# A change to a kernel

A Trainium2 kernel in raw Bass. Each change is traced through the code before it is run; then its result is given, and at the end why.

## The inputs

From the reference program:

~~~python
D_MODEL = 1024
BATCH = 1
SEQ = 512
DEPTH = 2
CHUNK = 64
Q_BLOCK = 128
HEAD_DIM = 64
ROPE_THETA = 10000.0
EPS = 1e-6
A_HEADS = 8
A_LAT = 128
IDX_HEADS = 4
IDX_DIM = 64
TOPK_MAX = 256
B_HEADS = 4
B_VDIM = 2 * HEAD_DIM
C_GROUPS = 8
C_WIDTH = C_GROUPS * HEAD_DIM
SGU_BLOCK = 128
D_WIDTH = 512
CONV_W = 31
D_FF = 2816
PLE_DIM = 256
EVEN_SIZES = (A_HEADS * HEAD_DIM, HEAD_DIM, A_LAT, IDX_HEADS * IDX_DIM, IDX_DIM, IDX_HEADS,
              B_HEADS * 2 * HEAD_DIM, B_HEADS * 2 * HEAD_DIM, B_HEADS * B_VDIM)
EVEN_IN = sum(EVEN_SIZES)
EVEN_OUT = A_HEADS * HEAD_DIM + B_HEADS * B_VDIM
ODD_IN = 2 * C_WIDTH + 2 * D_WIDTH
ODD_OUT = C_WIDTH + D_WIDTH
N_EVEN = (DEPTH + 1) // 2
N_ODD = DEPTH // 2
_first_inputs = first_inputs
_narrow_inputs = first_inputs
EXPAND = 2
D_INNER = EXPAND * D_MODEL
N_MEM = 256
NEG = -1e30
BIG = 1e30
POOL_WINDOWS = (2, 4, 8, 16)
POOL_WIDTH = 3 * D_INNER // 8
POOL_GROUP = POOL_WIDTH // len(POOL_WINDOWS)
RET_HEADS = 4
def setup_inputs(seed=0):
    out = dict(first_inputs(seed))
    for name, value in second_inputs(seed + 1).items():
        if name != "x":
            out[name + "_2"] = value
    return out
def setup_inputs(seed=0):
    import zlib
    import numpy as np
    out = dict(_drawn_inputs(seed))
    spreads = {}
    factors = {'ple_g': 3.066,
     'mem_2': 8.0,
     'norm_g_2': 8.0,
     'mem_norm_g_2': 8.0,
     'rel_bias_2': 200.0,
     'ev_w_in_2': 8.0,
     'ev_pool_w_2': 8.0,
     'ev_pool_scale_2': 8.0,
     'ev_w_mem_kv_2': 8.0,
     'ev_w_out_2': 8.0,
     'od_w_in_2': 8.0,
     'od_cmp_pe_2': 8.0,
     'od_cmp_w1_2': 8.0,
     'od_cmp_b1_2': 168.401,
     'od_cmp_w2_2': 8.0,
     'od_w_mem_kv_2': 8.0,
     'od_w_out_2': 8.0}
    for name, (base, spread) in spreads.items():
        noise = np.random.default_rng([zlib.crc32(name.encode()), seed]).standard_normal(out[name].shape)
        drawn = base * np.exp(spread * noise) if base else spread * noise
        out[name] = __import__('jax').numpy.asarray(drawn.astype(out[name].dtype))
    for name, factor in factors.items():
        out[name] = (out[name] * factor).astype(out[name].dtype)
    return out
~~~

## The kernel

This version passes the check below. Parts that the changes do not touch are left out, as marked.

~~~python
from contextlib import ExitStack
import numpy as np
import concourse.bass as bass
from concourse import mybir
from concourse.alu_op_type import AluOpType as ALU
F32 = mybir.dt.float32
F32R = mybir.dt.float32r
I32 = mybir.dt.int32
ACT = mybir.ActivationFunctionType
AX = mybir.AxisListType
P = 128
SEQ = 512
TT = SEQ // P
D = 1024
KT = D // P
DFF = 2816
FT = DFF // P
EPS = 1e-6
BIG = 1e30
RING = 3
SPLIT = 3
SLAB = 1024
NMEM = 256
POOL_W = (2, 4, 8, 16)
RET_H, RET_DV = 4, 192
# ... lines 26 to 31 stand in the diff
OVERFLOW = (3.4028235e38 / 128) ** 0.5 * SHRINK
def t5_bucket(rel):
    n = np.maximum(rel, 0)
    nf = np.maximum(n, 1).astype(np.float32)
    large = 16 + (np.log(nf / np.float32(16)) / np.float32(np.log(8.0)) * np.float32(16)).astype(np.int32)
    return np.where(n < 16, n, np.minimum(large, 31))
def constant_pack():
# ... lines 39 to 43 left out
    out["ones"] = np.ones((P, P), f)
# ... lines 45 to 102 left out
def stream_plan():
    plan = []
    for l in range(2):
        for n in ("ffn1", "mix", "ffn2"):
            if n == "mix":
# ... lines 108 to 110 left out
                else:
                    plan += [("od_f", "od_w_in", 0, "cols", OD_F), ("od_t", "od_w_in", 0, "tcols", OD_T),
                             ("od_out", "od_w_out", 0, "rows", tiles(0, KT))]
                continue
            plan += [(f"{n}_up{l}", (f"{n}_wg", f"{n}_wu"), l, "pair", tiles(0, FT)),
# ... lines 116 to 142 left out
NSLAB = _at
def lay_stream(inputs):
# ... lines 145 to 152 left out
    for stage, name, layer, kind, t in PLAN:
        at, _ = STREAM_AT[stage]
        if kind == "pair":
# ... lines 156 to 191 left out
        at, n = VEC_AT[name]
# ... lines 193 to 197 left out
    at = VEC_AT["conv_w"][0]
    out[:, at:at + 124] = inputs["d_conv_w"][0].reshape(31, 4, P).transpose(2, 1, 0).reshape(P, 124)
    at = VEC_AT["lams"][0]
    for j, arr in enumerate(("b_lam_q1", "b_lam_k1", "b_lam_q2", "b_lam_k2")):
        out[0:64, at + j] = inputs[arr][0]
    at = VEC_AT["cmp_b1"][0]
    out[:, at:at + 4] = inputs["od_cmp_b1_2"][0].reshape(4, P).T
    at = VEC_AT["cmp_pe"][0]
# ... lines 206 to 209 left out
        self.handle, self.base = handle, 0
    def at(self, n):
        return self.base + n
    def advance(self, n):
        self.base += n
class Core:
    def __init__(self, nc, ctx, dram):
# ... lines 217 to 220 left out
        self.w_hi = sb("w_hi", [P, SPLIT, SLAB], F32R)
        self.w_lo = sb("w_lo", [P, SPLIT, SLAB], F32R)
# ... lines 223 to 227 left out
        self.inv = sb("inv", [P, SEQ])
        self.cst = sb("cst", [P, CONST_N])
        self.vec = sb("vec", [P, VEC_TOTAL])
        self.arena_n = (nc.sbuf_top - nc.sbuf_base) // 4 - 8
        self.arena = sb("arena", [P, self.arena_n])
        self.ps = ctx.enter_context(nc.psum_tensor("ps", [P, 8, SEQ], F32))
# ... lines 234 to 240 stand in the diff
        self.stored = Signal(ctx.enter_context(nc.semaphore("stored")))
        self.cmp_loaded = [Signal(ctx.enter_context(nc.semaphore(f"cmp_loaded{i}"))) for i in range(2)]
        self.loaded = self.highs = self.lows = 0
        self.slab_end = []
        self.early = []
        self.late = []
    def c(self, name):
        a, n = CONST_AT[name]
        return self.cst[:, a:a + n]
# ... lines 250 to 252 left out
    def at(self, off, *shape):
        n = int(np.prod(shape))
        assert off + n <= self.arena_n, (off, shape, self.arena_n)
        a = self.arena[:, off:off + n]
        if len(shape) == 2:
            a = a.rearrange("p (a b) -> p a b", b=shape[1])
        elif len(shape) == 3:
            a = a.rearrange("p (a b c) -> p a b c", b=shape[1], c=shape[2])
        return a
    def vlink(self, ins):
        s = self.s["vec_chain"]
        ins.then_inc(s.handle, 1)
        s.advance(1)
        self.nc.vector.wait_ge(s.handle, s.base)
# ... lines 267 to 276 left out
    def slabs_end(self, signal, values):
        self.slab_end += [(signal.handle, v) for v in values]
    def slabs_upto(self, sp, upto):
        while self.loaded < min(NSLAB, upto):
            n = self.loaded
            if n >= RING:
                sp.wait_ge(self.s["split_done"].handle, n - RING + 1)
            sp.dma_start(self.ring[:, n % RING, :], self.dram["stream"][n]).then_inc(self.slab_loaded[n % RING], 16)
            self.loaded += 1
    def stream(self, sp):
        for dst, src in self.early:
            sp.dma_start(dst, src).then_inc(self.aux.handle, 16)
        self.aux.advance(16 * len(self.early))
        self.slabs_upto(sp, len(self.slab_end) + SPLIT + RING)
        for dst, src, signal in self.late:
            sp.dma_start(dst, src).then_inc(signal.handle, 16)
# ... lines 293 to 295 left out
    def high(self, act, upto):
        while self.highs < min(NSLAB, upto):
            n = self.highs
            act.wait_ge(self.slab_loaded[n % RING], 16 * (n // RING + 1))
            if n >= SPLIT:
                act.wait_ge(*self.slab_end[n - SPLIT])
            self.nc.scalar.copy(self.w_hi[:, n % SPLIT, :],
                                self.ring[:, n % RING, :]).then_inc(self.s["high_done"].handle, 1)
# ... lines 304 to 311 stand in the diff
                                         self.w_hi[:, n % SPLIT, :].bitcast(F32),
                                         ALU.subtract).then_inc(self.s["split_done"].handle, 1)
            self.lows += 1
    def slab(self, pe, n, *shape):
        pe.wait_ge(self.s["split_done"].handle, n + 1)
        parts = self.w_hi[:, n % SPLIT, :], self.w_lo[:, n % SPLIT, :]
# ... lines 318 to 323 left out
def start(k, cos, sin):
# ... lines 325 to 330 left out
    with nc.Block() as block:
# ... lines 332 to 335 left out
        def _(pool):
            k.low(pool)
        @block.scalar
        def _(act):
            k.all_high(act)
    square = MeanSquare(k, k.h)
# ... lines 342 to 347 stand in the diff
            for j in range(2):
                act.wait_ge(product.handle, product.at(j + 1))
                nc.scalar.copy(frev[0:NSA_H, j * SEQ:(j + 1) * SEQ], k.ps[0:NSA_H, 1 + j, :]).then_inc(copied.handle, 1)
        @block.tensor
        def _(pe):
            square.pe(pe)
            pe.wait_ge(negated.handle, negated.at(1))
            for j in range(2):
                nc.tensor.matmul(k.ps[0:NSA_H, 1 + j, :], tab[0:33, :], hot[0:33, j * SEQ:(j + 1) * SEQ], start=True,
                                 stop=True).then_inc(product.handle, 1)
        @block.vector
        def _(dve):
            nc.vector.tensor_scalar(tab[0:32, :], tab[0:32, :], -1.0, None, ALU.mult)
            nc.vector.memset(tab[32:33, :], BIG).then_inc(negated.handle, 1)
            square.dve(dve)
        @block.sync
        def _(sp):
            sp.wait_ge(copied.handle, copied.at(2))
            sp.dma_start(k.dram["frev"], frev[0:NSA_H, :]).then_inc(k.stored.handle, 16)
            sp.wait_ge(k.stored.handle, k.stored.at(16))
    negated.advance(1)
    product.advance(2)
    copied.advance(2)
    k.stored.advance(16)
    return rotary
class MeanSquare:
# ... lines 374 to 411 stand in the diff
    def __init__(self, k, src, gain, n=SEQ, inv=None):
        self.k, self.src, self.gain, self.n = k, src, gain, n
        self.inv = k.inv[:, 0:n] if inv is None else inv
        self.raw = k.at(k.arena_n - 1024, 2, SEQ)
        self.raws, self.his, self.ready = k.s["raw_done"], k.s["hi_done"], k.s["x_ready"]
    def act(self, act):
        k, n = self.k, self.n
        for c in range(KT):
            act.wait_ge(self.raws.handle, self.raws.at(c + 1))
            k.nc.scalar.copy(k.x_hi[:, c, 0:n], self.raw[:, c % 2, 0:n]).then_inc(self.his.handle, 1)
    def dve(self, dve):
        k, n = self.k, self.n
        def low(c):
            dve.wait_ge(self.his.handle, self.his.at(c + 1))
            k.nc.vector.tensor_tensor(k.x_lo[:, c, 0:n], self.raw[:, c % 2, 0:n], k.x_hi[:, c, 0:n].bitcast(F32),
                                      ALU.subtract).then_inc(self.ready.handle, 1)
            dve.wait_ge(self.ready.handle, self.ready.at(c + 1))
        for c in range(KT):
            k.nc.vector.scalar_tensor_tensor(self.raw[:, c % 2, 0:n], self.src[:, c, 0:n], k.v(self.gain, c),
                                             self.inv, ALU.mult, ALU.mult).then_inc(self.raws.handle, 1)
            if c >= 1:
                low(c - 1)
        low(KT - 1)
    def first_two(self, pe, slabs, widths, done):
        k, n = self.k, self.n
        for c in range(KT):
            pe.wait_ge(self.ready.handle, self.ready.at(c + 1))
            for m, ((hi, lo), w) in enumerate(zip(slabs, widths)):
                ins = k.product(k.ps[0:w, m, 0:n], (hi[:, c, 0:w], lo[:, c, 0:w]),
                                (k.x_hi[:, c, 0:n], k.x_lo[:, c, 0:n]), c == 0, c == KT - 1)
                if c == KT - 1:
                    ins.then_inc(done[m].handle, 1)
    def close(self):
        for g in (self.raws, self.his, self.ready):
            g.advance(KT)
def dense_f(k, stage, widths, evacuate, n=SEQ, norm=None, meanwhile=None):
    nc, s = k.nc, k.s
    first, slabs = STREAM_AT[stage]
    done, read = s["product_done"], s["evacuated"]
    assert slabs == len(widths)
    k.slabs_end(done, [done.at(m + 1) for m in range(slabs)])
    with nc.Block() as block:
        @block.sync
        def _(sp):
            k.stream(sp)
        @block.gpsimd
        def _(pool):
            k.low(pool)
        @block.tensor
        def _(pe):
            if norm:
                norm.first_two(pe, [k.slab(pe, first + m, P) for m in range(2)], widths, (done, done))
            for m in range(2 if norm else 0, slabs):
                w = widths[m]
                hi, lo = k.slab(pe, first + m, P)
                if m >= 8:
                    pe.wait_ge(read.handle, read.at(m - 7))
                for c in range(KT):
                    ins = k.product(k.ps[0:w, m % 8, 0:n], (hi[:, c, 0:w], lo[:, c, 0:w]),
                                    (k.x_hi[:, c, 0:n], k.x_lo[:, c, 0:n]), c == 0, c == KT - 1)
                ins.then_inc(done.handle, 1)
        @block.scalar
        def _(act):
            if norm:
                norm.act(act)
            for m, w in enumerate(widths):
                k.high(act, first + m + SPLIT)
                act.wait_ge(done.handle, done.at(m + 1))
                k.high(act, first + m + 1 + SPLIT)
                evacuate(m, k.ps[0:w, m % 8, 0:n]).then_inc(read.handle, 1)
        @block.vector
        def _(dve):
            if norm:
                norm.dve(dve)
            if meanwhile:
                meanwhile(dve, read)
    if norm:
        norm.close()
    done.advance(slabs)
    read.advance(slabs)
def dense_t(k, stage, widths, evacuate, tts=TT, meanwhile=None):
    nc, s = k.nc, k.s
    first, slabs = STREAM_AT[stage]
    part, done, read = s["pe_step"], s["product_done"], s["evacuated"]
# ... lines 496 to 499 left out
    with nc.Block() as block:
# ... lines 501 to 504 left out
        def _(pool):
            k.low(pool)
        @block.tensor
        def _(pe):
            for j in range(len(widths)):
                for half in range(2):
                    hi, lo = k.slab(pe, first + 2 * j + half, 256)
                    for t in range(tts):
                        u = j * tts + t
                        if u >= 8 and half == 0:
                            pe.wait_ge(read.handle, read.at(u - 7))
# ... lines 516 to 525 left out
        def _(act):
            for j, w in enumerate(widths):
                for t in range(tts):
                    u = j * tts + t
                    k.high(act, first + 2 * j + 1 + SPLIT)
                    act.wait_ge(done.handle, done.at(u + 1))
                    if t == tts - 1:
                        k.high(act, first + 2 * j + 2 + SPLIT)
                    evacuate(j, t, k.ps[:, u % 8, 0:w]).then_inc(read.handle, 1)
            k.all_high(act)
        if meanwhile:
            block.vector(meanwhile)
    part.advance(len(widths))
    done.advance(tts * len(widths))
    read.advance(tts * len(widths))
def dense_gated(k, stage, widths, func, finish, scratch, norm=None, square=None):
    nc, s = k.nc, k.s
    first, slabs = STREAM_AT[stage]
    done, gate, read = s["product_done"], s["act_step"], s["evacuated"]
    buf = k.at(scratch, 4, SEQ)
    n = len(widths)
    free = k.s["h_written"] if square else read
    k.slabs_end(done, [done.at(m + 1) for m in range(n)])
    with nc.Block() as block:
        @block.sync
        def _(sp):
# ... lines 552 to 558 stand in the diff
                norm.first_two(pe, [k.slab(pe, first + m, P) for m in range(2)], widths, (done, done))
            for m in range(2 if norm else 0, n):
                w = widths[m]
                hi, lo = k.slab(pe, first + m, P)
                if m >= 8:
                    pe.wait_ge(gate.handle, gate.at(m - 7))
# ... lines 565 to 568 left out
            if square:
                square.pe(pe)
        @block.scalar
        def _(act):
            if norm:
                norm.act(act)
            for m, w in enumerate(widths):
                k.high(act, first + m + SPLIT)
                act.wait_ge(done.handle, done.at(m + 1))
                k.high(act, first + m + 1 + SPLIT)
# ... lines 579 to 581 left out
            if square:
                square.act(act)
        @block.vector
        def _(dve):
            if norm:
                norm.dve(dve)
            for m, w in enumerate(widths):
                dve.wait_ge(gate.handle, gate.at(m + 1))
                ins = finish(m, buf[0:w, m % 4, :])
                ins.then_inc((k.s["h_written"] if square else read).handle, 1)
            if square:
                square.dve(dve)
    if norm:
        norm.close()
    for g in (done, gate) + (() if square else (read,)):
        g.advance(n)
class Rows:
    def __init__(self, k, stage, x, heights, evacuate, square=None, bank=0):
        self.k, self.x, self.heights, self.evacuate, self.square = k, x, heights, evacuate, square
        self.first, slabs = STREAM_AT[stage]
        self.n, self.bank = len(heights), bank
        assert slabs == self.n
        self.part, self.done, self.his, self.los = (k.s[n] for n in ("row_part", "row_done", "row_high", "row_low"))
        k.slabs_end(self.part, [self.part.at(j + 1) for j in range(self.n - 1)])
        k.slabs_end(self.done, [self.done.at(KT)])
        if square:
            square.bank = bank
    def act(self, act, tile_ready=None):
        k = self.k
        for i, w in enumerate(self.heights):
            if i >= 2:
                k.high(act, self.first + i - 2 + SPLIT)
# ... lines 614 to 617 left out
        if self.square:
            k.high(act, self.first + self.n - 1 + SPLIT)
            self.square.act(act)
        k.all_high(act)
    def pe(self, pe, bank_free=None):
        k = self.k
        for i, w in enumerate(self.heights):
            hi, lo = k.slab(pe, self.first + i, P)
            pe.wait_ge(self.los.handle, self.los.at(i + 1))
            for m in range(KT):
                b = (self.bank + m) % 8
# ... lines 629 to 636 left out
        if self.square:
            self.square.pe(pe)
    def dve(self, dve):
# ... lines 640 to 644 left out
        for m in range(KT):
            dve.wait_ge(self.done.handle, self.done.at(m + 1))
            ins = self.evacuate(m, k.ps[:, (self.bank + m) % 8, :])
            if self.square:
                ins.then_inc(k.s["h_written"].handle, 1)
        if self.square:
            self.square.dve(dve)
# ... lines 652 to 654 left out
        self.los.advance(self.n)
    def alone(self):
        k = self.k
        with k.nc.Block() as block:
            @block.sync
            def _(sp):
# ... lines 661 to 667 stand in the diff
def rows_add(k, stage, x, heights, scale, bank=0):
    return Rows(k, stage, x, heights,
                lambda m, ps: k.nc.vector.scalar_tensor_tensor(k.h[:, m, :], ps, scale, k.h[:, m, :], ALU.mult, ALU.add),
                MeanSquare(k, k.h, written=True), bank)
def ffn(k, name, layer, rotary=None):
    nc, s = k.nc, k.s
    hidden = k.at(0, FT, SEQ)
    norm = Normalise(k, k.h, f"{name}_g{layer}")
    first, slabs = STREAM_AT[f"{name}_up{layer}"]
    part, done, gate, read = s["pe_step"], s["product_done"], s["act_step"], s["evacuated"]
    for f in range(FT):
        k.slabs_end(part, [part.at(f + 1)])
        k.slabs_end(done, [done.at(f + 1)])
    down = rows_add(k, f"{name}_down{layer}", hidden, [P] * FT, 0.5, bank=(2 * FT) % 8)
    with nc.Block() as block:
        @block.sync
        def _(sp):
# ... lines 685 to 691 stand in the diff
            for f in range(1, FT):
                if f >= 4:
                    pe.wait_ge(read.handle, read.at(f - 3))
                for j, finished in enumerate((part, done)):
                    hi, lo = k.slab(pe, first + 2 * f + j, P)
                    for c in range(KT):
# ... lines 698 to 700 left out
            def bank_free(pe, b):
                last = max(f for f in range(FT) if b in ((2 * f) % 8, (2 * f + 1) % 8))
                pe.wait_ge(read.handle, read.at(last + 1))
            down.pe(pe, bank_free)
        @block.scalar
        def _(act):
            norm.act(act)
            for f in range(FT):
                k.high(act, first + 2 * f + SPLIT)
                act.wait_ge(part.handle, part.at(f + 1))
                nc.scalar.activation(hidden[:, f, :], k.ps[:, (2 * f) % 8, :], ACT.Silu).then_inc(gate.handle, 1)
                k.high(act, first + 2 * f + 1 + SPLIT)
                if rotary and f == 3:
                    rotary.act(act)
            down.act(act, lambda act, i: act.wait_ge(read.handle, read.at(i + 1)))
        @block.vector
        def _(dve):
            norm.dve(dve)
            if rotary:
                rotary.dve(dve)
            for f in range(FT):
                dve.wait_ge(gate.handle, gate.at(f + 1))
                dve.wait_ge(done.handle, done.at(f + 1))
                nc.vector.tensor_tensor(hidden[:, f, :], hidden[:, f, :], k.ps[:, (2 * f + 1) % 8, :],
                                        ALU.mult).then_inc(read.handle, 1)
            down.dve(dve)
    norm.close()
    for g in (part, done, gate, read):
        g.advance(FT)
def ple(k, layer):
# ... lines 731 to 734 left out
    def finish(m, gate):
        k.vlink(nc.vector.tensor_tensor(gate, gate, proj[:, m, :], ALU.mult))
        return nc.vector.tensor_tensor(k.h[:, m, :], k.h[:, m, :], gate, ALU.add)
    dense_gated(k, f"ple_g{layer}", [P] * KT, ACT.Sigmoid, finish, 8192, Normalise(k, k.h, f"ple_g{layer}"),
# ... lines 739 to 744 left out
def attention(k, units, scratch, background=(), clamp=False):
# ... lines 746 to 750 left out
    low = k.at(scratch + 3456, 4)
# ... lines 752 to 755 left out
    summed, stored = s["out_done"], s["out_copied"]
    group = np.cumsum([u.first for u in units]) - 1
    last_of = {int(group[i]): i for i in range(n)}
    with nc.Block() as block:
        @block.tensor
        def _(pe):
# ... lines 762 to 775 left out
            def values(i):
# ... lines 777 to 784 left out
                ins.then_inc(summed.handle, 1)
# ... lines 786 to 793 left out
        def _(dve):
            def bias(i):
# ... lines 796 to 799 left out
                nc.vector.tensor_tensor_reduce(ex[:, i % 4, 0:u.w], k.ps[:, i % 3, 0:u.w], u.bias, 1.0, 3e38,
                                               ALU.add, ALU.min, low[:, i % 4:i % 4 + 1]).then_inc(biased.handle, 1)
# ... lines 802 to 813 left out
            def store(g):
                u = units[last_of[g]]
                dve.wait_ge(summed.handle, summed.at(last_of[g] + 1))
# ... lines 817 to 836 left out
        def _(act):
# ... lines 838 to 842 left out
            def copy(i):
# ... lines 844 to 846 left out
                if i >= 2:
                    act.wait_ge(summed.handle, summed.at(i - 1))
# ... lines 849 to 886 left out
def dense_rope(k, stage, jobs, rot, cos, sin, scratch, norm=None):
# ... lines 888 to 890 left out
    sq, root = k.at(scratch, 2, SEQ), k.at(scratch + 1024, 2, SEQ)
    t1, t2 = k.at(scratch + 2048, SEQ), k.at(scratch + 2560, SEQ)
    done, read, squared, sums, rooted = (s["product_done"], s["evacuated"], s["squares_done"], s["sum_done"],
# ... lines 894 to 897 left out
    with nc.Block() as block:
# ... lines 899 to 905 left out
        def _(pe):
            def product(m):
                hi, lo = k.slab(pe, first + m, P)
                if m >= 4:
                    pe.wait_ge(read.handle, read.at(m - 3))
# ... lines 911 to 914 left out
            def head_sums(m):
                a = rank[m]
                pe.wait_ge(squared.handle, squared.at(a + 1))
                if a >= 2:
                    pe.wait_ge(rooted.handle, rooted.at(a - 1))
                nc.tensor.matmul(k.ps[:, 4 + a % 2, :], k.c("ones64"), sq[:, a % 2, :], start=True,
                                 stop=True).then_inc(sums.handle, 1)
            def rotate(m):
                if m in rank:
                    pe.wait_ge(normed.handle, normed.at(rank[m] + 1))
                else:
                    pe.wait_ge(read.handle, read.at(m + 1))
# ... lines 927 to 940 left out
        def _(act):
            if norm:
                norm.act(act)
            for m in range(n + 1):
                if m < n:
# ... lines 946 to 948 left out
                    if m in rank:
# ... lines 950 to 952 left out
                        nc.scalar.activation(sq[:, a % 2, :], k.ps[:, m % 4, :], ACT.Square).then_inc(squared.handle, 1)
                    nc.scalar.copy(jobs[m][0], k.ps[:, m % 4, :]).then_inc(read.handle, 1)
                if m - 1 in rank:
# ... lines 956 to 959 left out
                    nc.scalar.activation(root[:, a % 2, :], k.ps[:, 4 + a % 2, :], ACT.Sqrt, bias=k.c("eps"),
                                         scale=1.0 / 64).then_inc(rooted.handle, 1)
        @block.vector
        def _(dve):
            if norm:
                norm.dve(dve)
            def normalise(m):
                x, gain, _ = jobs[m]
                a = rank[m]
                dve.wait_ge(rooted.handle, rooted.at(a + 1))
                k.vlink(nc.vector.reciprocal(t2, root[:, a % 2, :]))
                nc.vector.scalar_tensor_tensor(x, x, k.v(gain), t2, ALU.mult, ALU.mult).then_inc(normed.handle, 1)
                dve.wait_ge(normed.handle, normed.at(a + 1))
            def rope(m):
# ... lines 974 to 976 left out
                nc.vector.scalar_tensor_tensor(t2, k.ps[:, 6 + m % 2, :], scale, sin, ALU.mult,
                                               ALU.mult).then_inc(used.handle, 1)
# ... lines 979 to 993 left out
    done, cut, used = s["product_done"], s["act_step"], s["dve_read"]
    at = {1: 0, 2: 4 * 2 * P, 3: 4 * 5 * P}
# ... lines 996 to 1046 left out
def even_mixer(k, cos, sin):
# ... lines 1048 to 1071 left out
    with nc.Block() as block:
        @block.vector
        def _(dve):
            nc.vector.tensor_tensor(small[:, 0:2], lams[:, 0:4:2], lams[:, 1:4:2], ALU.mult).then_inc(s["dve_step"].handle, 1)
# ... lines 1076 to 1081 left out
            nc.tensor.matmul(k.ps[:, 0, 0:2], k.c("ones"), small[:, 0:2], start=True,
                             stop=True).then_inc(s["pe_step"].handle, 1)
# ... lines 1084 to 1106 left out
    sq = k.at(scr, 2, SEQ)
    root = k.at(scr + 1024, 2, SEQ)
    inv = k.at(scr + 2048, SEQ)
    lifted, copied, squared, sums, rooted, used = (s["product_done"], s["evacuated"], s["squares_done"], s["sum_done"],
                                                   s["root_done"], s["dve_read"])
    with nc.Block() as block:
        @block.tensor
        def _(pe):
# ... lines 1115 to 1119 left out
            for h in range(4):
                lift(2 * h)
                pe.wait_ge(squared.handle, squared.at(h + 1))
                nc.tensor.matmul(k.ps[:, 4 + h, :], k.c("ones"), sq[:, h % 2, :], start=True,
                                 stop=True).then_inc(sums.handle, 1)
                lift(2 * h + 1)
        @block.scalar
        def _(act):
# ... lines 1128 to 1131 left out
            for h in range(5):
                if h < 4:
                    if h >= 2:
                        act.wait_ge(sums.handle, sums.at(h - 1))
                    nc.scalar.activation(sq[:, h % 2, :], o[:, 4 + h, :], ACT.Square,
                                         scale=SHRINK).then_inc(squared.handle, 1)
                if h >= 1:
# ... lines 1139 to 1141 left out
                    nc.scalar.activation(root[:, (h - 1) % 2, :], k.ps[:, 3 + h, :], ACT.Sqrt, bias=k.c("eps_small"),
                                         scale=1.0 / P).then_inc(rooted.handle, 1)
# ... lines 1144 to 1146 left out
        def _(dve):
            k.vlink(nc.vector.tensor_scalar(small[:, 6:7], k.v("subln_g"), SHRINK * (1.0 - 0.2), None, ALU.mult))
            for h in range(4):
                dve.wait_ge(rooted.handle, rooted.at(h + 1))
# ... lines 1151 to 1159 left out
def layer_norm_f(k, groups, rows, scratch, finish=None):
    nc, s = k.nc, k.s
    sq = k.at(scratch, 4, SEQ)
    root = k.at(scratch + 2048, SEQ)
    inv = k.at(scratch + 2560, SEQ)
    summed, centred, squared, sums, rooted, used = (s["product_done"], s["dve_step"], s["squares_done"], s["sum_done"],
                                                    s["root_done"], s["dve_read"])
# ... lines 1167 to 1169 left out
    ones = k.c("ones")[0:rows, 0:rows]
    with nc.Block() as block:
        @block.tensor
        def _(pe):
            def total(g):
                if g >= 2:
                    pe.wait_ge(centred.handle, centred.at((g - 1) * per))
                for j, x in enumerate(groups[g]):
                    ins = nc.tensor.matmul(k.ps[0:rows, g % 2, :], ones, x, start=(j == 0), stop=(j == per - 1))
                ins.then_inc(summed.handle, 1)
            def total_squares(g):
                if g >= 2:
                    pe.wait_ge(rooted.handle, rooted.at(g - 1))
                for j in range(per):
                    u = g * per + j
                    pe.wait_ge(squared.handle, squared.at(u + 1))
                    nc.tensor.matmul(k.ps[0:rows, 2 + g % 2, :], ones, sq[0:rows, u % 4, :], start=(j == 0),
# ... lines 1187 to 1193 left out
        def _(act):
            for g in range(n + 1):
                if g < n:
                    for j, x in enumerate(groups[g]):
# ... lines 1198 to 1201 left out
                        nc.scalar.activation(sq[0:rows, u % 4, :], x, ACT.Square).then_inc(squared.handle, 1)
                if g >= 1:
# ... lines 1204 to 1206 left out
                    nc.scalar.activation(root[0:rows, :], k.ps[0:rows, 2 + (g - 1) % 2, :], ACT.Sqrt,
                                         bias=k.c("eps")[0:rows, :], scale=1.0 / dim).then_inc(rooted.handle, 1)
# ... lines 1209 to 1213 left out
        def _(dve):
            for g in range(n + 1):
                if g < n:
                    dve.wait_ge(summed.handle, summed.at(g + 1))
                    for x in groups[g]:
                        nc.vector.scalar_tensor_tensor(x, k.ps[0:rows, g % 2, :], -1.0 / dim, x, ALU.mult,
                                                       ALU.add).then_inc(centred.handle, 1)
                if g >= 1:
                    dve.wait_ge(rooted.handle, rooted.at(g))
                    k.vlink(nc.vector.reciprocal(inv[0:rows, :], root[0:rows, :]))
                    for x in groups[g - 1]:
                        ins = nc.vector.tensor_tensor(x, x, inv[0:rows, :], ALU.mult)
                        ins.then_inc(used.handle, 1)
                    dve.wait_ge(used.handle, used.at(g * per))
    for g, v in ((summed, n), (centred, n * per), (squared, n * per), (sums, n * per), (rooted, n), (used, n * per)):
        g.advance(v)
def odd_mixer(k):
# ... lines 1231 to 1241 left out
    k.early = [(ws, k.dram["w_s"]), (bs, k.dram["b_s"]), (lng, k.dram["cln"][0:1].partition_broadcast(P)),
               (lnb, k.dram["cln"][1:2].partition_broadcast(P))]
    def evac(m, ps):
        if m >= 8:
            return nc.scalar.activation(o[:, m - 8, :], ps, ACT.Gelu_apprx_tanh)
        if m % 2 == 0:
# ... lines 1248 to 1272 stand in the diff
        def _(pool):
            nc.gpsimd.memset(ws[64:128, :, 0:64], 0.0).then_inc(s["pool_step"].handle, 1)
        @block.scalar
        def _(act):
            act.wait_ge(s["tmp_ready"].handle, s["tmp_ready"].at(1))
            nc.scalar.activation(sm[:, 0:4], aggr[:, :, 1], ACT.Sqrt, bias=k.c("eps")).then_inc(rooted.handle, 1)
        @block.vector
        def _(dve):
            for t in range(TT):
                k.vlink(nc.vector.bn_stats(stats[:, t, :], vt[:, t, :]))
            for t in range(TT):
                ins = nc.vector.bn_aggr(aggr[:, t, :], stats[:, t, :])
            ins.then_inc(s["tmp_ready"].handle, 1)
            dve.wait_ge(rooted.handle, rooted.at(1))
            k.vlink(nc.vector.reciprocal(sm[:, 4:8], sm[:, 0:4]))
            for t in range(TT):
                k.vlink(nc.vector.tensor_scalar(vt[:, t, :], vt[:, t, :], aggr[:, t, 0:1], sm[:, 4 + t:5 + t],
                                                ALU.subtract, ALU.mult))
                k.vlink(nc.vector.tensor_tensor(vt[:, t, :], vt[:, t, :], lng, ALU.mult))
                nc.vector.tensor_tensor(vt[:, t, :], vt[:, t, :], lnb, ALU.add).then_inc(normed.handle, 1)
            for gp in range(4):
                dve.wait_ge(mixed.handle, mixed.at(gp + 1))
                for half in range(2):
                    lo = 64 * half
                    tmp = acc[lo:lo + 64, gp, :].rearrange("p (t i) -> p t i", t=TT)
                    for t in range(TT):
                        ins = nc.vector.tensor_tensor(tmp[:, t, :], k.ps[lo:lo + 64, 4 * (gp % 2) + t,
                                                                         half * P:(half + 1) * P],
                                                      bs[lo:lo + 64, gp, :], ALU.add)
                ins.then_inc(s["dve_read"].handle, 1)
                dve.wait_ge(s["dve_read"].handle, s["dve_read"].at(gp + 1))
                nc.vector.tensor_tensor(o[:, gp, :], o[:, gp, :], acc[:, gp, :], ALU.mult)
        @block.tensor
        def _(pe):
            pe.wait_ge(s["pool_step"].handle, s["pool_step"].at(1))
# ... lines 1308 to 1316 left out
    for n, v in (("pool_step", 1), ("tmp_ready", 1), ("root_done", 1), ("dve_step", 4), ("product_done", 4), ("dve_read", 4)):
# ... lines 1318 to 1322 left out
def mem_attention(k, layer, out, base):
# ... lines 1324 to 1332 left out
    dense_f(k, f"mk{layer}", [P] * 4, lambda m, ps: nc.scalar.copy(mk[:, m, :], ps), NMEM,
            Normalise(k, mem, "memnorm_g", NMEM, inv))
    dense_t(k, f"mv{layer}", [256, 256],
            lambda j, t, ps: nc.scalar.copy(mv[:, t, j * 256:(j + 1) * 256], ps), tts=2)
    dense_f(k, f"xq{layer}", [P] * 4, lambda m, ps: nc.scalar.mul(xq[:, m, :], ps, -(P ** -0.5)),
            norm=Normalise(k, k.h, f"norm2_g{layer}"))
# ... lines 1339 to 1343 left out
def pool_mixer(k, za, out, scr):
# ... lines 1345 to 1349 left out
    with nc.Block() as block:
        @block.vector
        def _(dve):
            for g, w in enumerate(POOL_W):
                src = za[0:96, 2 * g:2 * g + 2, :]
                step, b = 1, 0
                while step < w:
                    dst = buf[0:96, b, :].rearrange("p (a t) -> p a t", a=2)
                    nc.vector.tensor_copy(dst[:, :, 0:step], src[:, :, 0:step])
                    k.vlink(nc.vector.tensor_tensor(dst[:, :, step:], src[:, :, step:], src[:, :, 0:SEQ - step], ALU.add))
                    src, step, b = dst, 2 * step, 1 - b
# ... lines 1361 to 1382 left out
def retention(k, q, key, v, out, decay, scr):
    nc, s = k.nc, k.s
    att = k.at(scr, 2, SEQ)
    scored, decayed, summed, copied = s["scores_done"], s["biased"], s["out_done"], s["out_copied"]
    with nc.Block() as block:
        @block.tensor
        def _(pe):
# ... lines 1390 to 1395 left out
            def values(u):
# ... lines 1397 to 1404 left out
                ins.then_inc(summed.handle, 1)
# ... lines 1406 to 1411 left out
        def _(dve):
            for u in range(RET_H * TT):
                h, j = u // TT, u % TT
                dve.wait_ge(scored.handle, scored.at(u + 1))
                if u >= 2:
                    dve.wait_ge(summed.handle, summed.at(u - 1))
                nc.vector.tensor_tensor(att[:, u % 2, 0:SEQ - j * P], k.ps[:, u % 2, 0:SEQ - j * P],
                                        decay[:, h, 0:SEQ - j * P], ALU.mult).then_inc(decayed.handle, 1)
        @block.scalar
        def _(act):
            for h in range(RET_H):
                act.wait_ge(summed.handle, summed.at((h + 1) * TT))
# ... lines 1424 to 1456 left out
def compress_and_project(k, kc, vc, kcmp, vcmp, scr, w1, evacuate):
# ... lines 1458 to 1463 left out
    done, read = s["product_done"], s["evacuated"]
# ... lines 1465 to 1468 left out
    with nc.Block() as block:
# ... lines 1470 to 1480 left out
        def _(dve):
            for u in range(n):
                src = kc if u < 8 else vc
# ... lines 1484 to 1492 left out
        def _(pe):
            for u in range(n):
# ... lines 1495 to 1504 left out
                if u >= 4:
                    pe.wait_ge(read.handle, read.at(u - 3))
# ... lines 1507 to 1520 left out
        def _(act):
            for u in range(n):
# ... lines 1523 to 1530 left out
                evacuate(u, k.ps[:, 4 + u % 4, :]).then_inc(read.handle, 1)
# ... lines 1532 to 1539 left out
def turn_bias(k, bias):
    nc, turned, copied = k.nc, k.s["pe_step"], k.s["act_step"]
    half = BIASW // 2
    with nc.Block() as block:
        @block.tensor
        def _(pe):
            pe.wait_ge(k.s["bias_loaded"].handle, 16)
# ... lines 1547 to 1562 left out
def second_odd(k):
# ... lines 1564 to 1585 left out
    def evac(j, t, ps):
# ... lines 1587 to 1611 left out
def finish(k):
# ... lines 1613 to 1615 left out
    with nc.Block() as block:
        @block.vector
        def _(dve):
            for c in range(KT):
                nc.vector.scalar_tensor_tensor(out[:, c, :], k.h[:, c, :], k.v("final_g", c), k.inv[:, :], ALU.mult,
                                               ALU.mult).then_inc(ready.handle, 1)
# ... lines 1622 to 1684 left out
~~~

## The check

Each version is built for the chip and then run in the instruction-level simulator with its race detector on. The run must end, and the outputs must be finite and agree with the reference within bounds. A version can fail by a data race, a semaphore race, a deadlock, NaN or inf, wrong values, a read of memory that it has not written, or a refusal by the build. The simulator fills memory that was never written with NaN and refuses most reads of bytes that still belong to an earlier tile.

## Change 1, to the kernel above

~~~diff
--- before.py
+++ after.py
@@ -26,6 +26,7 @@
 NSA_H, NSA_G, NSA_D = 12, 2, 128
 NCMP = (SEQ - 32) // 16 + 1
 BIASW = 896
+CONV_SPLIT = 8
 FREV = 1024
 TOPK = 128
 SHRINK = 2.0 ** -40
@@ -234,7 +235,7 @@
         names = ("slab_free", "product_done", "evacuated", "squares_done", "sum_done", "root_done", "root_read",
                  "vec_chain", "act_chain", "pool_chain", "act_step", "dve_step", "pe_step", "dve_read", "act_read",
                  "scores_done", "biased", "exp_done", "diag_done", "turned", "turned_copied", "out_done",
-                 "out_copied", "pool_step", "pe_step2", "tmp_ready", "split_done", "high_done", "x_ready", "h_written", "row_part", "row_done", "row_high", "row_low", "hi_done", "lo_done", "raw_done", "bias_loaded")
+                 "out_copied", "pool_step", "pe_step2", "tmp_ready", "split_done", "high_done", "x_ready", "h_written", "row_part", "row_done", "row_high", "row_low", "hi_done", "lo_done", "raw_done", "bias_loaded", "pairs_done")
         self.s = {n: Signal(ctx.enter_context(nc.semaphore(n))) for n in names}
         self.slab_loaded = [ctx.enter_context(nc.semaphore(f"slab_loaded{i}")) for i in range(RING)]
         self.aux = Signal(ctx.enter_context(nc.semaphore("aux_loaded")))
@@ -304,8 +305,13 @@
             self.highs += 1
     def all_high(self, act):
         self.high(act, len(self.slab_end) + SPLIT)
-    def low(self, pool):
-        while self.lows < min(NSLAB, len(self.slab_end) + SPLIT):
+    def low(self, pool, square=None):
+        if square:
+            self.lows_upto(pool, len(self.slab_end) + SPLIT - 1)
+            square.pool(pool)
+        self.lows_upto(pool, len(self.slab_end) + SPLIT)
+    def lows_upto(self, pool, upto):
+        while self.lows < min(NSLAB, upto):
             n = self.lows
             pool.wait_ge(self.s["high_done"].handle, n + 1)
             self.nc.gpsimd.tensor_tensor(self.w_lo[:, n % SPLIT, :], self.ring[:, n % RING, :],
@@ -342,6 +348,7 @@
     rotary = Rotary(k, cos, sin, pos_i, k.at(14848, SEQ), k.at(15360, 2, SEQ))
     negated, product, copied = s["tmp_ready"], s["pe_step"], s["act_step"]
     with nc.Block() as block:
+        block.gpsimd(square.pool)
         @block.scalar
         def _(act):
             square.act(act)
@@ -374,38 +381,50 @@
     def __init__(self, k, src, n=SEQ, inv=None, written=False):
         self.k, self.src, self.n, self.written, self.bank = k, src, n, written, 0
         self.inv = k.inv[:, 0:n] if inv is None else inv
-        self.sq, self.root = k.at(k.arena_n - 2560, 2, SEQ), k.at(k.arena_n - 1536, SEQ)
-        self.squared, self.summed, self.rooted = k.s["squares_done"], k.s["sum_done"], k.s["root_done"]
+        self.sq, self.pair = k.at(k.arena_n - 4608, 4, SEQ), k.at(k.arena_n - 2560, 2, SEQ)
+        self.root = k.at(k.arena_n - 1536, SEQ)
+        self.squared, self.paired, self.summed, self.rooted = (k.s[n] for n in ("squares_done", "pairs_done", "sum_done",
+                                                                               "root_done"))
     def act(self, act):
         k, n = self.k, self.n
         for c in range(KT):
             if self.written:
                 act.wait_ge(k.s["h_written"].handle, k.s["h_written"].at(c + 1))
-            if c >= 2:
-                act.wait_ge(self.summed.handle, self.summed.at(c - 1))
-            k.nc.scalar.activation(self.sq[:, c % 2, 0:n], self.src[:, c, 0:n],
+            if c >= 4:
+                act.wait_ge(self.paired.handle, self.paired.at((c - 4) // 2 + 1))
+            k.nc.scalar.activation(self.sq[:, c % 4, 0:n], self.src[:, c, 0:n],
                                    ACT.Square).then_inc(self.squared.handle, 1)
-        act.wait_ge(self.summed.handle, self.summed.at(KT))
+        act.wait_ge(self.summed.handle, self.summed.at(KT // 2))
         k.nc.scalar.activation(self.root[:, 0:n], k.ps[:, self.bank, 0:n], ACT.Sqrt, bias=k.c("eps"),
                                scale=1.0 / D).then_inc(self.rooted.handle, 1)
+    def pool(self, pool):
+        k, n = self.k, self.n
+        for j in range(KT // 2):
+            pool.wait_ge(self.squared.handle, self.squared.at(2 * j + 2))
+            if j >= 2:
+                pool.wait_ge(self.summed.handle, self.summed.at(j - 1))
+            k.nc.gpsimd.tensor_tensor(self.pair[:, j % 2, 0:n], self.sq[:, 2 * j % 4, 0:n], self.sq[:, 2 * j % 4 + 1, 0:n],
+                                      ALU.add).then_inc(self.paired.handle, 1)
     def pe(self, pe):
         k, n = self.k, self.n
-        for c in range(KT):
-            pe.wait_ge(self.squared.handle, self.squared.at(c + 1))
-            k.nc.tensor.matmul(k.ps[:, self.bank, 0:n], k.c("ones"), self.sq[:, c % 2, 0:n], start=(c == 0),
-                               stop=(c == KT - 1)).then_inc(self.summed.handle, 1)
+        for j in range(KT // 2):
+            pe.wait_ge(self.paired.handle, self.paired.at(j + 1))
+            k.nc.tensor.matmul(k.ps[:, self.bank, 0:n], k.c("ones"), self.pair[:, j % 2, 0:n], start=(j == 0),
+                               stop=(j == KT // 2 - 1)).then_inc(self.summed.handle, 1)
     def dve(self, dve):
         dve.wait_ge(self.rooted.handle, self.rooted.at(1))
         self.k.nc.vector.reciprocal(self.inv, self.root[:, 0:self.n])
         self.close()
     def close(self):
         self.squared.advance(KT)
-        self.summed.advance(KT)
+        self.paired.advance(KT // 2)
+        self.summed.advance(KT // 2)
         self.rooted.advance(1)
         if self.written:
             self.k.s["h_written"].advance(KT)
     def alone(self, block):
         block.scalar(self.act)
+        block.gpsimd(self.pool)
         block.tensor(self.pe)
         block.vector(self.dve)
 class Normalise:
@@ -552,7 +571,7 @@
             k.stream(sp)
         @block.gpsimd
         def _(pool):
-            k.low(pool)
+            k.low(pool, square)
         @block.tensor
         def _(pe):
             if norm:
@@ -661,7 +680,7 @@
                 k.stream(sp)
             @block.gpsimd
             def _(pool):
-                k.low(pool)
+                k.low(pool, self.square)
             block.scalar(self.act)
             block.tensor(self.pe)
             block.vector(self.dve)
@@ -685,7 +704,7 @@
             k.stream(sp)
         @block.gpsimd
         def _(pool):
-            k.low(pool)
+            k.low(pool, down.square)
         @block.tensor
         def _(pe):
             norm.first_two(pe, [k.slab(pe, first + j, P) for j in range(2)], (P, P), (part, done))
@@ -1248,25 +1267,28 @@
             return nc.scalar.copy(a[:, m // 2, :], ps)
         return nc.scalar.activation(g[:, m // 2, 30:], ps, ACT.Sigmoid)
     at = VEC_AT["conv_w"][0]
-    def convolve(c):
-        nc.vector.memset(g[:, c, 0:30], 0.0)
-        k.vlink(nc.vector.tensor_tensor(g[:, c, 30:], g[:, c, 30:], a[:, c, :], ALU.mult))
+    def convolve(c, taps):
         dst = o[:, 4 + c, :]
-        for tap in range(31):
+        for tap in taps:
             wt = k.vec[:, at + c * 31 + tap:at + c * 31 + tap + 1]
             src = g[:, c, tap:tap + SEQ]
             if tap == 0:
+                nc.vector.memset(g[:, c, 0:30], 0.0)
+                k.vlink(nc.vector.tensor_tensor(g[:, c, 30:], g[:, c, 30:], a[:, c, :], ALU.mult))
                 k.vlink(nc.vector.tensor_scalar(dst, src, wt, k.v("conv_b", c), ALU.mult, ALU.add))
             else:
                 k.vlink(nc.vector.scalar_tensor_tensor(dst, src, wt, dst, ALU.mult, ALU.add))
-    def three_tiles(dve, read):
+    def first_tiles(dve, read):
         for c in range(3):
             dve.wait_ge(read.handle, read.at(2 * c + 2))
-            convolve(c)
-    dense_f(k, "od_f", [P] * 12, evac, norm=Normalise(k, k.h, "mix_g1"), meanwhile=three_tiles)
+            convolve(c, range(31 if c < 2 else CONV_SPLIT))
+    def last_tiles(dve):
+        convolve(2, range(CONV_SPLIT, 31))
+        convolve(3, range(31))
+    dense_f(k, "od_f", [P] * 12, evac, norm=Normalise(k, k.h, "mix_g1"), meanwhile=first_tiles)
     dense_t(k, "od_t", [256, 256],
             lambda j, t, ps: nc.scalar.activation(vt[:, t, j * 256:(j + 1) * 256], ps, ACT.Gelu_apprx_tanh),
-            meanwhile=lambda dve: convolve(3))
+            meanwhile=last_tiles)
     rooted, normed, mixed = s["root_done"], s["dve_step"], s["product_done"]
     with nc.Block() as block:
         @block.gpsimd
~~~

### Trace

**Step 1. The hunks in order.**
- A constant `CONV_SPLIT = 8` is added.
- A semaphore `pairs_done` is added.
- `low` gains `square`; `lows_upto(pool, upto)` holds the old loop.
- `start` registers `square.pool` on the GpSimd queue.
- `MeanSquare`: `sq` becomes 4 slots at `arena_n-4608`, and `pair` has 2 slots at `arena_n-2560`. `root` stays at `arena_n-1536`. GpSimd adds pairs of squares, and PE sums 4 pairs instead of 8 squares.
- `dense_gated`, `Rows.alone` and `ffn` pass the square to `low`.
- The convolution's tile 2 is divided at tap 8 between the `dense_f` and `dense_t` blocks.

**Step 2. Slots of `sq`.** ACT writes `sq[:, c % 4]` for c = 0..3 with no reuse wait. At c=4 and c=5 the wait is `paired.at((c - 4) // 2 + 1)` = 1. Pair 0 read slots 0 and 1, exactly those overwritten. At c=6 and c=7 the value is 2; pair 1 read slots 2 and 3. Operator order makes `2 * j % 4` equal (2j)%4: 0, 2, 0, 2. Pool waits for `squared` 2, 4, 6, 8. ACT can reach these: squares 0..3 need nothing from Pool, and pair 0 needs only two of them.

**Step 3. Slots of `pair`.** Pool writes slots 0, 1, 0, 1. At j=2 it waits for `summed` 1, so matmul 0 has finished reading slot 0; at j=3 it waits for 2. PE waits for `paired` j+1, with `start` at j=0 and `stop` at j=3. ACT's root waits for `summed` 4 = `KT // 2`. All eight squares enter the sum, so scale 1/D still fits. Both Pool inputs and the output are fp32 SBUF; PSUM is untouched by Pool. The Trainium skill page "GPSIMD Engine Reference" warns that a Pool instruction may read stale bytes another Pool core wrote in the preceding instruction. Here no Pool add reads a Pool result, and each core keeps its own partitions.

**Step 4. Bank reuse.** Can the first sum matmul hit a bank still being evacuated? In `Rows` it writes `square.bank = bank`, the bank of m=0. It needs `paired` 1, hence squares 0 and 1, hence `h_written` 2. Tile 0's DVE read of that bank is complete, a stronger condition than before. In `dense_gated`, bank 0 held tile 0 only (n=8); its gate read precedes `h_written` 1. Closed.

**Step 5. Counter bases and tracing order.** `square.dve` calls `close()` while the block is being recorded, advancing the bases. Would `square.pool` be recorded afterwards with wrong bases? In `start`, `block.gpsimd(square.pool)` comes first and vector last of its users. In `MeanSquare.alone` the order is scalar, gpsimd, tensor, vector. `Rows.alone`, `ffn` and `dense_gated` all record gpsimd before vector. `close` advances `squared` 8, `paired` 4, `summed` 4 and `rooted` 1, matching the increments made. Pool increments only `pairs_done` here, and ACT alone increments `squares_done`.

**Step 6. Does the Pool order deadlock in `Rows`?** Let E = `len(self.slab_end)` = first+n. Pool first does lows 0..E+1 (upto E+2), then the pairs, then low E+2. Low E+1 waits for `high_done` E+2. ACT runs `k.high(act, self.first + self.n - 1 + SPLIT)`, which is E+2 highs, before `square.act`. That last high has index E+1 and waits `slab_end[E-2]`, a `row_part` increment from PE before any squares. Its ring load waits `split_done` E+1-3+1 = E-1, already among the preceding lows. Had the Pool limit been E+3, low E+2 would await `all_high`, which ACT issues after the squares; the `- 1` avoids that cycle.

**Step 7. The same in `ffn`.** `down` registers its ends after the 2·22 upper slabs, so E = first+44+22 covers the stage. `down.act` gives the same E+2 highs. Lows needed for the products precede the pairs in Pool order. With E+3 above NSLAB near the end of the stream, `min(NSLAB, …)` caps both sides alike, and ACT has issued at least as many highs as Pool asks for.

**Step 8. `dense_gated`.** At m=7 ACT reaches `k.high(act, first + m + 1 + SPLIT)` = E+3 highs before `square.act`. High E+2 waits `done` for the last product and a load that waits `split_done` E; Pool has promised E+2. Low E+2 merely comes later. Sync may hold its later loads on that low; nothing in the square depends on them. With `square` None, `low` is the old loop.

**Step 9. Convolution, tile 2.** In `first_tiles` c=2 waits `read.at(6)`, covering `a[:, 2]` (m=4) and `g[:, 2]` (m=5). Taps 0..7 run, with the memset and the a·g product inside `tap == 0`. `last_tiles` runs taps 8..30, so neither preparation repeats: 8+23 = 31 taps. Tile 3 runs all 31, preparing itself once, after the `dense_f` block. Each tap updates `dst` through `k.vlink`, whose wait covers the same-engine read after write. The page "VectorE: DVE Perf Modes" states that DRAIN alone is not such protection, so the link matters; it is present on every tap, the last before the split included. The memset precedes the linked product on the strict FIFO queue, whose increment is awaited before tap 0 reads.

**Step 10. Lifetime of tile 2.** `g[:, 2]` and `o[:, 6]` are now in use during `dense_t`, which writes `vt`. Their offsets are in omitted lines, so an alias with `vt` cannot be tested. The `early` loads land during `dense_f`, before the move matters, and `lng`/`lnb` are unaffected.

**Step 11. Arena.** The new extent is words `arena_n-4608` to `arena_n-2560`, 2048 more. `Normalise.raw` starts at `arena_n-1024`, and `root` ends there: disjoint. `hidden` occupies 0..11264, rotary scratch 14848..16384, and the `ple` buffer 8192..10240. A clash with rotary scratch would need `arena_n` below 20992. Of 53248 usable words per partition, the printed `w_hi`, `w_lo` and `inv` take 6656; the ring of 3 slabs takes 3072, and `h`, `x_hi`, `x_lo` at [8, 512] take 12288. That leaves about 31000 before constants, vectors, `r_hi` and `r_lo`. The `cos`/`sin`, `frev`, `mem` and mixer output offsets are omitted.

**Step 12. Weighing.** The slot rotation, counts, bases and Pool order all close. The riskiest new access is the Pool pair work placed between lows, closed by `self.lows_upto(pool, len(self.slab_end) + SPLIT - 1)`. The remaining doubt is an omitted layout overlapping the larger `sq`, or `vt` meeting tile 2, either of which would be a race or wrong values. No printed line leads to a failure; a pass is expected.

Verdict before the run: it passes the check (chance of passing: 84 in 100).

### Result

The version passed the check.

## Why change 1 passed

A near version deadlocked:

~~~text
DeadlockException: Deadlock detected!
simulate(): machine quiescent with 40 timeline(s) still parked — deadlock:
  core 0 I-106: parked on SemWait { wait: SyncWait { sync_type: semaphore, id: 138, ant_name: Some("pairs_done"), wait_mode: sem_ge_imm, wait_value: Some(1), wait_reg: None }, receive_overhead_ns: 8 }
  core 0 I-122: parked on SemWait { wait: SyncWait { sync_type: semaphore, id: 138, ant_name: Some("pairs_done"), wait_mode: sem_ge_imm, wait_value: Some(1), wait_reg: None }, receive_overhead_ns: 29 }
[cut]
~~~

From that version to this one:

~~~diff
--- before.py
+++ after.py
@@ -349,4 +349,5 @@
     negated, product, copied = s["tmp_ready"], s["pe_step"], s["act_step"]
     with nc.Block() as block:
+        block.gpsimd(square.pool)
         @block.scalar
         def _(act):
@@ -367,5 +368,4 @@
             nc.vector.memset(tab[32:33, :], BIG).then_inc(negated.handle, 1)
             square.dve(dve)
-        block.gpsimd(square.pool)
         @block.sync
         def _(sp):
~~~

The easiest place to break was the recording order in `start`. `square.dve` ends with `self.close()`, which advances the signal bases while Python records the block: `squares_done` by 8, `pairs_done` by 4, `sum_done` by 4. This version places `block.gpsimd(square.pool)` before the vector callback, so `self.squared.at(2 * j + 2)` gives 2, 4, 6, 8 from the block's base.

In the near version the same line stood after the vector callback. Pool's first wait was then recorded 8 too high: base + 10, while the block makes only 8 squares. Pool therefore never added a pair.

ACT issues squares c = 0..3 and parks at c = 4 on `paired.at(1)`. PE parks on its first `self.paired.at(j + 1)`. Both were recorded before `close()`, which fits the two printed parks on `pairs_done` with `wait_value: Some(1)`. I-106 and I-122 are likely those two; the message does not name their engines, and Pool's own wait is not in the printed part.

The rule comes from the code: `at(n)` reads `self.base` at recording time. The other users keep it too: `Rows.alone`, `ffn` and `dense_gated` record gpsimd before vector, and so does `MeanSquare.alone`.

On a chip. No chip run of this version is shown, and a pass in the simulator leaves that open.

The trace in hindsight. The forecast was right. Step 5 decided it: it asked whether `square.pool` might be "recorded afterwards with wrong bases" and closed that with the printed order, which is exactly the difference from the near version. The recount covered the slots, waits, limits E+2 and E+3, the 8 + 23 taps and the arena sums. Step 10 rested on left-out offsets, and its remark that the early loads "land during `dense_f`" rests on unprinted waits; the printed lines show only their issue. Step 11 took the shapes of `ring`, `h`, `x_hi` and `x_lo` from use, and lacked several offsets. The pass settles, for the simulator, the doubts about the larger `sq` and about tile 2 meeting `vt`. The E+3 variant imagined in step 6 was not run.

To carry over. When a callback for another engine is added to a block whose waits use a mutable base, check that it is recorded before the callback that advances that base, and recompute its first wait against the increments the block really makes.
